# A change to a kernel

A Trainium2 kernel in raw Bass for eight cores. Each change is traced through the code before it is run; then its result is given, and at the end why.

## The inputs

From the reference program:

~~~python
D_MODEL = 1024
BATCH = 8
SEQ = 8192
DEPTH = 2
GRID_W = 64
CTX_LEN = 256
N_MIXERS = 2
EXPAND = 2
D_INNER = EXPAND * D_MODEL
CONV_WIDTH = 31
HEAD_DIM = 128
N_Q_HEADS = D_INNER // HEAD_DIM
N_KV_HEADS = N_Q_HEADS // 4
GROUP = N_Q_HEADS // N_KV_HEADS
KV_DIM = N_KV_HEADS * HEAD_DIM
ROPE_AXIS_DIM = HEAD_DIM // 2
ROPE_THETA = 10000.0
Q_BLOCK = 128
RMS_EPS = 1e-6
LN_EPS = 1e-5
kernel_name = "hybrid_conformer_gqa_prefix_dit"
def setup_inputs(seed: int = 0) -> dict:
    key = jax.random.key(seed)
    ks = jax.random.split(key, 32)
    f32 = jnp.float32
    D, E = D_MODEL, D_INNER
    def nrm(k, shape, scale):
        return jax.random.normal(k, shape, f32) * scale
    return {
        "x": nrm(ks[0], (BATCH, SEQ, D), 1.0),
        "c": nrm(ks[1], (BATCH, D), 1.0),
        "ctx": nrm(ks[2], (BATCH, CTX_LEN, D), 1.0),
        "c_ctx": nrm(ks[3], (D,), 1.0),
        "l0_norm_g": 1.0 + nrm(ks[4], (D,), 0.02),
        "l0_ada_w": nrm(ks[5], (D, 3 * D), D ** -0.5),
        "l0_ada_b": nrm(ks[6], (3 * D,), 0.01),
        "l0_w_in": nrm(ks[7], (D, 3 * E), D ** -0.5),
        "l0_b_in": nrm(ks[8], (3 * E,), 0.01),
        "l0_dw_w": nrm(ks[9], (CONV_WIDTH, E), CONV_WIDTH ** -0.5),
        "l0_dw_b": nrm(ks[10], (E,), 0.01),
        "l0_ln_g": 1.0 + nrm(ks[11], (E,), 0.02),
        "l0_ln_b": nrm(ks[12], (E,), 0.01),
        "l0_w_out": nrm(ks[13], (E, D), E ** -0.5),
        "l0_b_out": nrm(ks[14], (D,), 0.01),
        "l1_norm_g": 1.0 + nrm(ks[15], (D,), 0.02),
        "l1_ada_w": nrm(ks[16], (D, 3 * D), D ** -0.5),
        "l1_ada_b": nrm(ks[17], (3 * D,), 0.01),
        "l1_w_in": nrm(ks[18], (D, 2 * E + 2 * KV_DIM), D ** -0.5),
        "l1_q_norm_g": 1.0 + nrm(ks[19], (HEAD_DIM,), 0.02),
        "l1_k_norm_g": 1.0 + nrm(ks[20], (HEAD_DIM,), 0.02),
        "l1_w_out": nrm(ks[21], (E, D), E ** -0.5),
        "final_norm_g": 1.0 + nrm(ks[22], (D,), 0.02),
    }
~~~

## The kernel

This version passes the check below. Parts that the changes do not touch are left out, as marked.

~~~python
import contextlib
import numpy as np
import concourse.bass as bass
import concourse.mybir as mybir
from concourse.bass_utils import run_bass_kernel_spmd
F32 = mybir.dt.float32
BF16 = mybir.dt.bfloat16
ALU = mybir.AluOpType
AF = mybir.ActivationFunctionType
AX = mybir.AxisListType
D = 1024
E = 2048
NK = 8
NCH = 16
CW = 31
HALO = 15
WIN = 96
CTX = 256
NQH = 16
NKV = 4
KVD = 512
W1C = 2 * E + 2 * KVD
# ... lines 23 to 28 left out
class Buf:
    __slots__ = ("name", "last_write", "reads", "parts", "prev")
    def __init__(self, name=""):
        self.name = name
        self.last_write = None
        self.reads = {}
        self.parts = {}
        self.prev = {}
# ... lines 37 to 44 left out
class FW:
    def __init__(self, nc, stack):
        self.nc = nc
        self.sems = {}
        self.E = {}
        for e in ENGS:
            self.sems[f"tl_{e}"] = stack.enter_context(nc.semaphore(f"tl_{e}"))
            self.E[e] = EngState(e)
            for i in range(N_DMA_SEMS[e]):
                k = f"dq_{e}_{i}"
                self.sems[k] = stack.enter_context(nc.semaphore(k))
                self.E[e].dma_sems.append([k, 0])
    def _collect(self, eng, reads, writes, after=()):
# ... lines 58 to 108 left out
    def op(self, eng, name, kw, reads=(), writes=(), signal=True, args=(), also=None, first=False):
        fn = (lambda e, name=name, args=args, kw=kw: getattr(e, name)(*args, **kw))
        st = self.E[eng]
        waits = self._collect(eng, reads, writes, self._part(also, first, ()))
        if signal:
            st.n += 1
            ev = (f"tl_{eng}", st.n)
        else:
            assert eng == "tensor"
            ev = (f"tl_{eng}", st.n + 1)
        st.queue.append((waits, fn, (f"tl_{eng}", 1) if signal else None))
        self._post(ev, reads, writes)
        if also is not None:
            also.parts[ev[0]] = max(also.parts.get(ev[0], 0), ev[1])
        return ev
    def dma(self, eng, out, in_, reads=(), writes=(), after=(), also=None, first=False, **kw):
        st = self.E[eng]
        slot = st.dma_sems[st.dma_rr % len(st.dma_sems)]
        st.dma_rr += 1
        k = slot[0]
        waits = self._collect(eng, reads, writes, self._part(also if not writes else None, first, after.items() if after else ()))
        if slot[1] > 0 and st.seen.get(k, 0) < slot[1]:
            st.seen[k] = slot[1]
            waits.append((k, slot[1]))
        slot[1] += 16
        ev = (k, slot[1])
        st.queue.append((waits, (lambda e, o=out, i=in_, kw=kw: e.dma_start(out=o, in_=i, **kw)), (k, 16)))
        self._post(ev, reads, writes)
        if also is not None and not writes:
            also.parts[ev[0]] = max(also.parts.get(ev[0], 0), ev[1])
        return ev
# ... lines 140 to 179 left out
class Pool:
    def __init__(self, nc, stack, name, shape, dtype, n, psum=False):
        self.items = []
        for i in range(n):
            mk = nc.psum_tensor if psum else nc.sbuf_tensor
            t = stack.enter_context(mk(f"pl_{name}{i}", shape, dtype))
            self.items.append((t, Buf(f"{name}{i}")))
        self.i = 0
    def get(self):
        it = self.items[self.i % len(self.items)]
        self.i += 1
        return it
class Ring:
    def __init__(self, items):
        self.items = items
        self.i = 0
    def get(self):
        it = self.items[self.i % len(self.items)]
        self.i += 1
        return it
def build_program(L=SEQ):
    assert L % 512 == 0
    NKEY = CTX + L
    NKC = NKEY // 128
    nc = bass.Bass("TRN2", target_bir_lowering=False)
    def din(name, shape):
        return nc.dram_tensor(name, list(shape), F32, kind="ExternalInput").ap()
    x_d = din("x", [L, D]); c_d = din("c", [D]); ctx_d = din("ctx", [CTX, D]); cctx_d = din("c_ctx", [D])
    l0_norm_g = din("l0_norm_g", [D]); l0_ada_w = din("l0_ada_w", [D, 3 * D]); l0_ada_b = din("l0_ada_b", [3 * D])
    l0_w_in = din("l0_w_in", [D, 3 * E]); l0_b_in = din("l0_b_in", [3 * E]); l0_dw_w = din("l0_dw_w", [CW, E])
    l0_dw_b = din("l0_dw_b", [E]); l0_ln_g = din("l0_ln_g", [E]); l0_ln_b = din("l0_ln_b", [E])
    l0_w_out = din("l0_w_out", [E, D]); l0_b_out = din("l0_b_out", [D])
    l1_norm_g = din("l1_norm_g", [D]); l1_ada_w = din("l1_ada_w", [D, 3 * D]); l1_ada_b = din("l1_ada_b", [3 * D])
    l1_w_in = din("l1_w_in", [D, W1C]); l1_q_norm_g = din("l1_q_norm_g", [128]); l1_k_norm_g = din("l1_k_norm_g", [128])
    l1_w_out = din("l1_w_out", [E, D]); final_norm_g = din("final_norm_g", [D])
    ident_d = din("ident", [128, 128]); cos_d = din("rope_cos", [L, 64]); sin_d = din("rope_sin", [L, 64])
# ... lines 216 to 222 stand in the diff
    hT_d = dscr("hT0", [(CTX + L) // 128, 128, NK * 128], BF16)
    vC_d = dscr("vC", [NBCK * WIN + 32, E], BF16)
    vL_d = dscr("vL", [NBLK * WIN + 32, E], BF16)
    coC_d = dscr("coC", [NBCK * WIN, E], F32)
    coL_d = dscr("coL", [NBLK * WIN, E], F32)
    w1in_bf = dscr("w1in_bf", [128, NK, W1C], BF16)
    w1out_bf = dscr("w1out_bf", [128, NCH, D], BF16)
    modrow = dscr("modrow", [2, 2, 3 * D], F32)
    gbrow = dscr("gbrow", [2, D], F32)
    x1_d = dscr("x1", [L, D], F32)
    ctx1_d = dscr("ctx1", [CTX, D], F32)
    qT_d = dscr("qT", [NQH, 128, L], BF16)
    kT_d = dscr("kT", [NKV, 128, NKEY], BF16)
    V_d = dscr("V", [NKV, 128, NKC, 128], BF16)
    szT_d = dscr("szT", [NQH, 128, L], BF16)
    with contextlib.ExitStack() as top:
        fw = FW(nc, top)
        def T(stack, name, shape, dt):
            return stack.enter_context(nc.sbuf_tensor("sb_" + name, list(shape), dt))
        ident = T(top, "ident", [128, 128], F32); identb = T(top, "identb", [128, 128], BF16)
        onesb = T(top, "onesb", [128, 128], BF16)
        binc = T(top, "binc", [128, 3 * NCH], F32);
        mod1 = T(top, "mod1", [128, 2, 16], F32)
        mhalf = T(top, "mhalf", [128, 32], F32)
        Bc = Buf("consts")
        PSALL = top.enter_context(nc.psum_tensor("psall", [128, 4096], F32))
        PSW = [PSALL[:, i * 1024:(i + 1) * 1024] for i in range(4)]
        PS = [PSALL[:, i * 512:(i + 1) * 512] for i in range(8)]
        PB = [Buf(f"ps{i}") for i in range(8)]
        NTC = CTX // 128
        NTL = L // 128
        NBC = -(-CTX // WIN)
# ... lines 255 to 264 stand in the diff
            ebig = T(ph, "ebig", [CW, WIN + 128], BF16); Beb = Buf()
            hq_p = Pool(nc, ph, "hq", [128, NK, 128], BF16, 4)
            t1_p = Pool(nc, ph, "t1", [128, 512], F32, 2)
            th_p = Pool(nc, ph, "th", [128, 512], F32, 2)
            ta_p = Pool(nc, ph, "ta", [128, 512], F32, 2)
            vst_p = Pool(nc, ph, "vst0", [128, 512], BF16, 4)
            vsb_p = Pool(nc, ph, "vsb", [128, NBA, 128], BF16, 2)
            tz_p = Pool(nc, ph, "toep", [128, 128, WIN], BF16, 1)
            co_p = Pool(nc, ph, "cost", [128, NBA, 128], F32, 1)
# ... lines 274 to 282 stand in the diff
            gate_p = Pool(nc, ph, "gatef", [128, D], F32, 1)
            GA = [((PS[0], Buf()), (PS[1], Buf())), ((PS[2], Buf()), (PS[3], Buf()))]
            CV = [(PS[4], Buf()), (PS[5], Buf())]
            TG = [(PS[6], Buf()), (PS[7], Buf())]
            Bmr = [Buf(), Buf()]
# ... lines 288 to 293 stand in the diff
                xt, Bxt = xt_p.get()
                fw.dma("sync", xt[:, :], (x_d if kind else ctx_d)[i * 128:(i + 1) * 128, :], writes=[Bxt])
                return xt, Bxt
            def load_wq(q):
                wq, Bwq = wqs[q % 2], Bwqs[q % 2]
# ... lines 299 to 304 stand in the diff
            def f32v(t):
                return t[:, :, :].rearrange("p a b -> p (a b)").bitcast(F32) if t.dtype == BF16 else t[:, :, :].rearrange("p a b -> p (a b)")
            ada_in = ((l0_ada_w, l0_ada_b), (l1_ada_w, l1_ada_b))
            def ada_load(l, n, buf):
                t, Bt = buf
                v = f32v(t)[:, 0:4096].rearrange("p (k n) -> p k n", k=NK)
                fw.dma("sync", v, ada_in[l][0].rearrange("(p k) n -> p k n", k=NK)[:, :, n * 512:(n + 1) * 512], writes=[Bt])
                return v, Bt
            def ada_rows(l, n, ld, bank):
# ... lines 314 to 317 left out
                fw.dma("sync", ab[:, :], ada_in[l][1][n * 512:(n + 1) * 512].partition_broadcast(2), writes=[Bab])
                for k in range(NK):
                    fw.op("tensor", "matmul", dict(out=ps_[0:2, 0:512], lhsT=condT[:, :, k], rhs=v[:, k, :], start=(k == 0), stop=(k == NK - 1)),
                          reads=[Bt, Bcond], writes=[Bps], signal=(k == NK - 1))
# ... lines 322 to 353 left out
            def background():
# ... lines 355 to 363 left out
                fw.dma("sync", gate[0][:, :], modrow[0, 0, 2 * D:3 * D].partition_broadcast(128), reads=[Bmr[0]], writes=[gate[1]])
                ld = ada_load(1, 0, vsb_p.items[0])
                yield
                for n in range(6):
                    nld = ada_load(1, n + 1, vsb_p.items[(n + 1) % 2]) if n < 5 else None
                    yield
                    ada_rows(1, n, ld, CV[n % 2])
                    ld = nld
                    yield
                for i in range(4):
                    yield from fold(l0_w_out, w0out_bf[0], i, "vector", gate)
                gate = gate_p.get()
                fw.dma("sync", gate[0][:, :], modrow[0, 1, 2 * D:3 * D].partition_broadcast(128), reads=[Bmr[0]], writes=[gate[1]])
                for i in range(4):
                    yield from fold(l0_w_out, w0out_bf[1], i, "gpsimd", gate)
                ada_cols()
                fw.dma("sync", gate[0][:, :], modrow[1, 0, 2 * D:3 * D].partition_broadcast(128), reads=[Bmr[1]], writes=[gate[1]])
                yield
# ... lines 382 to 390 stand in the diff
            fw.dma("sync", craw[:, 0, :], c_d.rearrange("(p k) -> p k", k=NK), writes=[Bcond])
            fw.dma("sync", craw[:, 1, :], cctx_d.rearrange("(p k) -> p k", k=NK), writes=[], also=Bcond)
            abufs = [tz_p.items[0], vsb_p.items[0], vsb_p.items[1], co_p.items[0]]
# ... lines 394 to 396 left out
            fw.dma("sync", ident[:], ident_d, writes=[Bc])
            load_wq(0)
            fw.op("scalar", "activation", dict(out=condT[:], in_=craw[:], func=AF.Silu), reads=[Bcond], writes=[Bcond])
            fw.op("vector", "tensor_copy", dict(out=identb[:], in_=ident[:]), reads=[Bc], writes=[Bc])
            fw.op("vector", "memset", dict(ap=onesb[:], constant=1.0), writes=[Bc])
            fw.op("vector", "memset", dict(ap=mhalf[:, :], constant=-0.5), writes=[Bc])
# ... lines 403 to 407 left out
            fw.op("vector", "tensor_copy", dict(out=ebig[:, WIN:WIN + CW], in_=ident[0:CW, 0:CW]), reads=[Bc], writes=[Beb])
# ... lines 409 to 434 left out
            def front_b(ti):
                xt, Bxt, ss, Bss = xs[ti]
                xb, Bxb = xb_p.get()
# ... lines 438 to 442 left out
            def front_c(ti):
                xb, Bxb = xs.pop(ti)
                ho, Bho = hq_p.get()
# ... lines 446 to 453 left out
            def load_h(ti):
                h, Bh = hq_p.get()
                fw.dma("scalar", h[:].rearrange("p k t -> p (k t)"), hT_d[ti], reads=[Bht[ti]], writes=[Bh])
                return h, Bh
            def conv_steps(q, after):
                def load_v(cg):
                    v, Bv = vsb_p.items[0]
                    c0 = cg * 128
# ... lines 462 to 513 left out
            def glu_tail(p):
                th, Bth, ta, Bta, q, ti = p
# ... lines 516 to 524 left out
            bsteps = None
            bg = background()
            cst = casts()
            for q in range(4):
# ... lines 529 to 541 left out
                for ti in range(len(tiles)):
                    if q == 0:
                        if ti + 4 < len(tiles):
                            xs[ti + 4] = load_x(ti + 4)
                        if ti + 2 < len(tiles):
                            front_r(ti + 2)
                        next(bg, None)
                        if ti == len(tiles) - 2:
                            load_wq(1)
# ... lines 551 to 558 stand in the diff
                    (pg, Bpg), (pa, Bpa) = GA[ti % 2]
                    for (ps_, Bps, off) in ((pg, Bpg, 512), (pa, Bpa, 0)):
                        while q > 0 and acc >= 0.0:
                            step = next(bsteps, None)
# ... lines 563 to 565 left out
                        if q == 0 and off == 0 and ti + 1 < len(tiles):
                            hs[ti + 1] = front_c(ti + 1)
                        acc += PER_SLOT
                        for k in range(NK):
                            fw.op("tensor", "matmul", dict(out=ps_[:, :], lhsT=h[:, k, :], rhs=wqs[q % 2][:, k, off:off + 512], start=(k == 0), stop=(k == NK - 1)),
                                  reads=[Bh, Bwqs[q % 2][k // 2]], writes=[Bps], signal=(k == NK - 1))
# ... lines 572 to 576 left out
                    if q == 0 and ti + 2 < len(tiles):
                        front_b(ti + 2)
                    fw.op("vector", "tensor_tensor", dict(out=ta[:, :], in0=pa[:, :], in1=bag[:, 0:512], op=ALU.add), reads=[Bpa, Bbag], writes=[Bta])
                    tail = (th, Bth, ta, Bta, q, ti)
                    if q == 0 and ti + 3 < len(tiles):
                        front_a(ti + 3)
                glu_tail(tail)
                for g in (bg,) if q == 0 else (bsteps, cst) if q == 2 else (bsteps,):
                    for _ in g:
                        pass
                if q == 0:
                    Bco = co_p.items[0][1]
                    for b in Bch:
# ... lines 590 to 605 stand in the diff
            sl_p = Pool(nc, ph, "sl", [128, E], BF16, 2)
            sz_p = [(T(ph, f"szc{i}", [128, NCH, 512], BF16), [Buf() for _ in range(NCH)]) for i in range(2)]
            wg_p = Pool(nc, ph, "wgt", [128, NCH, 128], BF16, 2)
            xr_p = Pool(nc, ph, "xrc", [128, D], F32, 5)
            ZP = [(PS[0], Buf()), (PS[1], Buf())]
            TP = [(PS[2], Buf()), (PS[3], Buf())]
            OP = [(PS[4], Buf()), (PS[5], Buf())]
            XT = [(PS[6], Buf()), (PS[7], Buf())]
# ... lines 614 to 622 stand in the diff
            def set_gate(ci):
                fw.dma("sync", w0out[:], w0out_bf[ci], writes=[Bw0out])
                fw.dma("sync", gbo[:], gbrow[ci].partition_broadcast(128), writes=[Bg])
            blocks = [(0, 0, NTC)] + [(1, b * 4, 4) for b in range(NTL // 4)]
            def load_hz(bi):
                kind, j0, n = blocks[bi]
                hz, Bhz = hz_p.get()
                g0 = (NTC if kind else 0) + j0
                fw.dma("sync", hz[:, 0:n, :, :].rearrange("p j k t -> p j (k t)"), hT_d[g0:g0 + n].rearrange("j p f -> p j f"), writes=[Bhz])
                return hz, Bhz, n
            zc = [0]
            def z_step(c, hzs, szs):
                hz, Bhz, n = hzs
                sz, Bsz = szs
# ... lines 637 to 647 stand in the diff
                co, Bco = co_p.get(); xr, Bxr = xr_p.get()
                fw.dma("sync", co[:, :], (coL_d if kind else coC_d)[r0:r0 + 128, :], writes=[Bco])
                fw.dma("sync", xr[:, :], (x_d if kind else ctx_d)[r0:r0 + 128, :], writes=[Bxr])
                return dict(co=co, Bco=Bco, xr=xr, Bxr=Bxr, bi=bi, j=j, kind=kind, r0=r0)
            def ln_a(t):
# ... lines 653 to 658 left out
                fw.op("gpsimd", "tensor_tensor", dict(out=mv[:, 3:4], in0=mv[:, 2:3], in1=mhalf[:, 0:1], op=ALU.pow), reads=[Bmv, Bc], writes=[Bmv])
# ... lines 660 to 669 left out
            def tr(t, szs):
                sl, Bsl, j = t["sl"], t["Bsl"], t["j"]
                sz, Bsz = szs
# ... lines 673 to 703 left out
            def h_pre(t):
# ... lines 705 to 708 left out
                fw.op("gpsimd", "tensor_tensor", dict(out=ss[:, :], in0=ss[:, :], in1=mhalf[:, 0:1], op=ALU.pow), reads=[Bss, Bc], writes=[Bss])
                fw.op("vector", "tensor_scalar", dict(out=xn[:, :], in0=xr[:, :], scalar1=ss[:, 0:1], scalar2=None, op0=ALU.mult), reads=[Bxr, Bss], writes=[Bxn])
                t["xn"] = (xn, Bxn)
            def h_tr(t):
                xn, Bxn = t["xn"]
                ho, Bho = ho_p.get()
                ci = 1 - t["kind"]
                for half in range(2):
                    pt, Bpt = XT[half]
                    for kk in range(4):
                        k = half * 4 + kk
                        fw.op("tensor", "transpose", dict(out=pt[:, kk * 128:(kk + 1) * 128], in_=xn[:, k * 128:(k + 1) * 128], identity=ident[:, :]),
                              reads=[Bxn, Bc], writes=[Bpt], signal=(kk == 3))
                    for kk in range(4):
                        k = half * 4 + kk
# ... lines 724 to 742 stand in the diff
                    bi, j = seq[i]
                    n = blocks[bi][2]
                    if i + 2 < N:
                        T_[i + 2] = load_tile(*seq[i + 2])
# ... lines 747 to 760 stand in the diff
                    o_step(T_[i - 1])
                    if i < N and T_[i - 1]["kind"] != T_[i]["kind"]:
                        set_gate(0)
                if i + 1 < N:
                    ln_b(T_[i + 1])
                if 1 <= i <= N:
                    o_fin(T_[i - 1])
                    h_pre(T_[i - 1])
# ... lines 769 to 777 stand in the diff
            hs_p = Pool(nc, ph, "hs", [128, 20], F32, 3)
            cs_p = Pool(nc, ph, "cs", [128, 2, 64], F32, 3)
            tab_p = Pool(nc, ph, "tab", [128, 2, 2, 128], F32, 2)
            qr_p = Pool(nc, ph, "qr", [128, 20, 128], BF16, 2)
            qst_p = Pool(nc, ph, "qst", [128, 20, 256], BF16, 2)
            vst_p = Pool(nc, ph, "vst", [128, 4, KVD], BF16, 2)
            szst_p = Pool(nc, ph, "szst", [128, 4, 512], BF16, 2)
            QB = [(PS[i], Buf()) for i in range(3)]
            ZB = [(PS[3 + i], Buf()) for i in range(2)]
            RB = [(PS[5 + i], Buf()) for i in range(3)]
            qc = [0]
            zc = [0]
            blocks = [(0, CTX // 128, True, 0)] + [(b * 512, 4, False, CTX + b * 512) for b in range(L // 512)]
            def load_hT(bi):
                s0, n, is_ctx, key0 = blocks[bi]
                h, Bh = hT_p.get()
# ... lines 794 to 804 stand in the diff
                tab, Btab = tab_p.get()
                for w in range(2):
                    for g in range(2):
                        fw.op("gpsimd", "tensor_tensor", dict(out=tab[:, g, w, :].rearrange("p (a b i) -> p a b i", a=2, b=2), in0=G[:, g, :].rearrange("p (a b i) -> p a b i", a=2, b=2),
                                                              in1=cs[:, w, :].rearrange("p (a i) -> p a i", a=2).unsqueeze(2).to_broadcast([128, 2, 2, 32]), op=ALU.mult),
                              reads=[Bcs, BG], writes=[], also=Btab, first=(w == 0 and g == 0))
                tl["tab"] = (tab, Btab)
            def group(tl, g):
                h, Bh = tl["hT"]
                j = tl["j"]
# ... lines 815 to 822 stand in the diff
                    tl["first"] = False
                    fw.op("scalar", "activation", dict(out=scr[:, g * 4:(g + 1) * 4, :].rearrange("p h d -> p (h d)"), in_=pq[:, :], func=AF.Square),
                          reads=[Bpq], writes=[], also=Bscr, first=f)
                    fw.op("scalar", "copy", dict(out=qk[:, g * 4:(g + 1) * 4, :].rearrange("p h d -> p (h d)"), in_=pq[:, :]),
                          reads=[Bpq], writes=[], also=Bqk, first=f)
                else:
                    vst, Bvst = tl["vst"]
                    fw.op("scalar", "copy", dict(out=vst[:, j, :], in_=pq[:, :]), reads=[Bpq], writes=[], also=Bvst, first=(j == 0))
            def z_step(tl, i):
                h, Bh = tl["hT"]
                c = tl["j"] * 4 + i
                if i == 0:
                    tl["sz"] = szst_p.get()
                sz, Bsz = tl["sz"]
# ... lines 837 to 845 stand in the diff
                    fw.dma("gpsimd", szT_d[c - 3:c + 1, :, s0:s0 + 512].rearrange("c p t -> p c t"), sz[:, :, :], reads=[Bsz])
            def stats(tl):
                nh0 = tl["nh0"]
# ... lines 849 to 853 left out
                fw.op("gpsimd", "tensor_tensor", dict(out=hs[:, nh0:20], in0=hs[:, nh0:20], in1=mhalf[:, nh0:20], op=ALU.pow), reads=[Bhs, Bc], writes=[Bhs])
# ... lines 855 to 878 left out
            def turn(tl, gi):
# ... lines 880 to 883 left out
                for h in range(h0, h1):
                    fw.op("tensor", "transpose", dict(out=pv[:, (h - h0) * 128:(h - h0 + 1) * 128], in_=qr[:, h, :], identity=identb[:, :]),
                          reads=[Bqr, Bc], writes=[Bpt], signal=(h == h1 - 1))
# ... lines 887 to 892 left out
                t0, key0 = tl["t0"] - 128, tl["key0"] - 128
                if not tl["is_ctx"]:
                    fw.dma("gpsimd", qT_d[:, :, t0:t0 + 256].rearrange("h p t -> p h t"), qst[:, 0:16, :], reads=[Bqst])
                fw.dma("gpsimd", kT_d[:, :, key0:key0 + 256].rearrange("h p t -> p h t"), qst[:, 16:20, :], reads=[Bqst])
                if not tl["last"]:
                    return
                vst, Bvst = tl["vst"]
# ... lines 900 to 916 stand in the diff
                    rope(tiles[i - 1])
                old = tiles[i - 2] if i >= 2 else None
                og = ([2] if old["is_ctx"] else [0, 1, 2]) if old else []
                if i < N:
                    tl = tiles[i]
                    bi, j = tl["bi"], tl["j"]
                    if j == 0:
                        tl["vst"] = vst_p.get()
                        if bi >= 1 and bi + 1 < len(blocks):
                            hTs[bi + 1] = load_hT(bi + 1)
                    else:
                        tl["vst"] = tiles[i - 1]["vst"]
                    tl["qst"] = qst_p.get() if j % 2 == 0 else tiles[i - 1]["qst"]
                    if i + 1 < N and not tiles[i + 1]["is_ctx"] and "cs" not in tiles[i + 1]:
                        load_cs(tiles[i + 1])
                    tl["hT"] = hTs[bi]
                    tl["qk"] = qk_p.get()
                    tl["scr"] = scr_p.get()
                    if not tl["is_ctx"]:
                        tables(tl)
                        for gi in range(4):
                            group(tl, gi)
                            z_step(tl, gi)
# ... lines 940 to 947 left out
                else:
                    for gi in og:
                        turn(old, gi)
            fw.barrier()
            fw.flush()
        with contextlib.ExitStack() as ph:
            w1out = T(ph, "w1out", [128, NCH, D], BF16); Bwo = Buf()
            fng = T(ph, "fng", [128, D], F32); Bfn = Buf()
            kT_p = Pool(nc, ph, "kTh", [128, NKEY], BF16, 2)
            V_p = Pool(nc, ph, "Vh", [128, NKC, 128], BF16, 2)
# ... lines 958 to 963 left out
            w_p = [(T(ph, f"wblk{i}", [128, NQH, 512], BF16), [Buf() for _ in range(NQH)]) for i in range(2)]
            xr_p = Pool(nc, ph, "xr3", [128, D], F32, 3)
            junk = T(ph, "junk3", [128, D], BF16); Bjunk = Buf()
            ss_p = Pool(nc, ph, "ss3", [128, 1], F32, 3)
            scale = 128.0 ** -0.5
            NQB = L // 512
            NT3 = -(-NKC // 3)
            assert NT3 >= 4
            FILL0 = min(9, NT3 - 1)
            LAG = 2
# ... lines 974 to 982 stand in the diff
                qb, h = divmod(u, NQH)
                qblk, Bq = q_p.get(); szb, Bszb = szb_p.get()
                fw.dma("sync", qblk[:, :], qT_d[h, :, qb * 512:(qb + 1) * 512], writes=[Bq])
                fw.dma("sync", szb[:, :], szT_d[h, :, qb * 512:(qb + 1) * 512], writes=[Bszb])
                return qblk, Bq, szb, Bszb
# ... lines 988 to 997 left out
            def finish(qb, j):
                xr, Bxr = xrs.pop((qb, j))
                t0 = qb * 512 + j * 128
# ... lines 1001 to 1012 left out
            def proj_unit(h, qb, wb, Bwb, bank, Bbank):
# ... lines 1014 to 1017 left out
                for i in range(8):
# ... lines 1019 to 1030 left out
                    yield
            def make_unit(u, kv, qs, wb, Bwb):
                kTh, BkT, Vh, BV = kv
                qblk, Bq, szb, Bszb = qs
# ... lines 1035 to 1039 left out
                def s_stage(t):
                    st_, Bst_ = SB[srr[0] % 2]
                    srr[0] += 1
                    n = min(3, NKC - 3 * t)
                    for i in range(n):
# ... lines 1045 to 1051 stand in the diff
                    pts[t] = (pT, BpT)
                    if t == 1:
                        p0, Bp0 = pts[0]
# ... lines 1055 to 1063 left out
                def pv_stage(t):
                    pT, BpT = pts.pop(t)
                    n = min(3, NKC - 3 * t)
                    for i in range(n):
                        kc = 3 * t + i
                        fw.op("tensor", "matmul", dict(out=po[:, :], lhsT=Vh[:, kc, :], rhs=pT[:, i * 512:(i + 1) * 512],
                                                       start=(kc == 0), stop=(kc == NKC - 1)),
                              reads=[BV, BpT], writes=[Bpo], signal=(i == n - 1))
# ... lines 1072 to 1074 left out
                def den_stage():
                    fw.op("tensor", "matmul", dict(out=po[:, :], lhsT=onesb[:, :], rhs=acc[:, 0:512], start=True, stop=True),
                          reads=[Bc, Bacc], writes=[Bpo])
                    rden, Brd = rden_p.get()
                    fw.op("vector", "reciprocal", dict(out=rden[:, :], in_=po[:, :]), reads=[Bpo], writes=[Brd])
                    fw.op("vector", "tensor_tensor", dict(out=wb[:, h, :], in0=osb[:, :], in1=rden[:, :], op=ALU.mult),
# ... lines 1081 to 1088 stand in the diff
            nkv = None
            wb, Bwb = w_p[0]
            wprev = None
            for u in range(NU):
# ... lines 1093 to 1098 left out
                cur = make_unit(u, kv, qs.pop(u), wb, Bwb)
# ... lines 1100 to 1162 left out
def kernel(**inputs):
    x = np.asarray(inputs["x"])
    B, L, _ = x.shape
# ... lines 1166 to 1172 left out
~~~

## The check

Each version is built for the chip and then run in the instruction-level simulator with its race detector on. The run must end, and the outputs must be finite and agree with the reference within bounds. A version can fail by a data race, a semaphore race, a deadlock, NaN or inf, wrong values, a read of memory that it has not written, or a refusal by the build. The simulator fills memory that was never written with NaN and refuses most reads of bytes that still belong to an earlier tile.

## Change 1, to the kernel above

~~~diff
--- before.py
+++ after.py
@@ -216,7 +216,7 @@
     out_d = nc.dram_tensor("out", [L, D], F32, kind="ExternalOutput").ap()
     def dscr(name, shape, dt):
         return nc.dram_tensor(name, list(shape), dt).ap()
-    w0z_bf = dscr("w0z_bf", [128, NK, E], BF16)
+    sz0_d = dscr("sz0", [1 + L // 512, 128, NCH, 512], BF16)
     w0out_bf = dscr("w0out_bf", [2, 128, NCH, D], BF16)
     NBCK, NBLK = -(-CTX // WIN), -(-L // WIN)
     hT1_d = dscr("hT1", [(CTX + L) // 128, 128, NK * 128], BF16)
@@ -255,10 +255,13 @@
         NBL = -(-L // WIN)
         NB = NBC + NBL
         NBA = max(NB, 64)
+        wqs = [T(top, f"wq{i}", [128, NK, 1024], BF16) for i in range(2)]
+        hzb = [T(top, f"hzb{i}", [128, 4, NK, 128], BF16) for i in range(2)]
+        PRE = [16, 14] + [6 if b < 12 else 0 for b in range(2, 1 + L // 512)]
+        Bh1 = [Buf() for _ in range((CTX + L) // 128)]
         with contextlib.ExitStack() as ph:
             stage = Pool(nc, ph, "stage", [48, 128], F32, 2)
             craw = T(ph, "craw", [128, 2, NK], F32); condT = T(ph, "condT", [128, 2, NK], F32); Bcond = Buf()
-            wqs = [T(ph, f"wq{i}", [128, NK, 1024], BF16) for i in range(2)]
             Bwqs = [[Buf() for _ in range(NK // 2)] for _ in range(2)]
             bag = T(ph, "bag", [128, 1024], F32); Bbag = Buf()
             dwb = T(ph, "dwb", [CW, E], BF16); Bdw = Buf()
@@ -274,9 +277,11 @@
             dwbb_p = Pool(nc, ph, "dwbb", [128, 128], F32, 2)
             xt_v = wqs[1][:, :, :].rearrange("p k n -> p (k n)").bitcast(F32)
             xt_p = Ring([(xt_v[:, i * D:(i + 1) * D], Bwqs[1][i]) for i in range(4)])
-            jk = T(ph, "jk", [128, D], BF16); Bjk = Buf()
-            xb_p = Pool(nc, ph, "xb", [128, D], BF16, 3)
-            gm_b = T(ph, "gmb", [128, D], F32); sh_b = T(ph, "shb", [128, D], F32); Bgm = Buf()
+            xj = hzb[0][:, :, :, :].rearrange("p j k t -> p j (k t)")
+            xb_p = Ring([(xj[:, i, :], Buf()) for i in range(3)])
+            jk = xj[:, 3, :]; Bjk = Buf()
+            gms = hzb[1][:, :, :, :].rearrange("p j k t -> p (j k t)").bitcast(F32)
+            gm_b = gms[:, 0:D]; sh_b = gms[:, D:2 * D]; Bgm = Buf()
             ssq = Pool(nc, ph, "ssq", [128, 1], F32, 4)
             row_p = Pool(nc, ph, "row", [2, 512], F32, 1)
             ab_p = Pool(nc, ph, "abr", [2, 512], F32, 2)
@@ -288,6 +293,7 @@
             Bch = [Buf(), Buf()]
             tiles = [(0, i) for i in range(NTC)] + [(1, i) for i in range(NTL)]
             Bht = [Buf() for _ in tiles]
+            HB = [[Bjk] + [b for _, b in xb_p.items], [Bgm]]
             Bz0 = Buf()
             def load_x(ti):
                 kind, i = tiles[ti]
@@ -299,6 +305,10 @@
                 for k in range(NK):
                     fw.dma("gpsimd", wq[:, k, :].rearrange("p (s n) -> p s n", s=2), l0_w_in[k * 128:(k + 1) * 128, 0:2 * E].rearrange("p (s n) -> p s n", s=2)[:, :, q * 512:(q + 1) * 512],
                            writes=[] if k % 2 else [Bwq[k // 2]], also=Bwq[k // 2] if k % 2 else None)
+            def load_wz(i, ks):
+                for k in ks:
+                    fw.dma("gpsimd", wqs[i][:, k, :], l0_w_in[k * 128:(k + 1) * 128, 2 * E + i * 1024:2 * E + (i + 1) * 1024],
+                           writes=[] if k % 2 else [Bwqs[i][k // 2]], also=Bwqs[i][k // 2] if k % 2 else None)
             def load_bag(q):
                 fw.dma("sync", bag[:, 0:512], l0_b_in[q * 512:(q + 1) * 512].partition_broadcast(128), writes=[Bbag])
                 fw.dma("sync", bag[:, 512:1024], l0_b_in[E + q * 512:E + (q + 1) * 512].partition_broadcast(128), writes=[], also=Bbag)
@@ -382,9 +392,6 @@
                 for i in range(4):
                     yield from fold(l1_w_out, w1out_bf, i, "gpsimd", gate)
             def casts():
-                for k in range(NK):
-                    fw.dma("gpsimd", w0z_bf[:, k, :], l0_w_in[k * 128:(k + 1) * 128, 2 * E:3 * E])
-                    yield
                 for k in range(NK):
                     fw.dma("gpsimd", w1in_bf[:, k, :], l1_w_in[k * 128:(k + 1) * 128, :])
                     yield
@@ -551,8 +558,11 @@
                     else:
                         if ti + 2 < len(tiles):
                             hs[ti + 2] = load_h(ti + 2)
-                        if q < 3 and ti == 6:
-                            load_wq(q + 1)
+                        if ti == 6:
+                            if q < 3:
+                                load_wq(q + 1)
+                            else:
+                                load_wz(0, range(NK))
                         if q < 3 and ti % 3 == 0:
                             next(cst, None)
                     h, Bh = hs.pop(ti)
@@ -590,16 +600,56 @@
                         for k, v in [*b.reads.items()] + ([b.last_write] if b.last_write else []):
                             Bco.reads[k] = max(Bco.reads.get(k, 0), v)
                 bsteps = conv_steps(q, done)
-            for _ in bsteps:
+            zblocks = [(0, NTC)] + [(NTC + b * 4, 4) for b in range(NTL // 4)]
+            NZ = min(12, len(zblocks))
+            ZT = [GA[0][0], GA[0][1], GA[1][0], GA[1][1]]
+            zn = [0]
+            def z_load(bi, slot):
+                g0, n = zblocks[bi]
+                Bs = HB[slot]
+                fw.dma("gpsimd", hzb[slot][:, 0:n, :, :].rearrange("p j k t -> p j (k t)"), hT_d[g0:g0 + n].rearrange("j p f -> p j f"),
+                       reads=[Bht[g] for g in range(g0, g0 + n)], writes=Bs)
+                return hzb[slot], Bs[0], n
+            def z_early(bi, c, h):
+                hz, Bhz, n = h
+                pz, Bpz = ZT[zn[0] % 4]
+                zn[0] += 1
+                for k in range(NK):
+                    fw.op("tensor", "matmul", dict(out=pz[:, 0:n * 128].rearrange("p (j t) -> p j t", t=128), lhsT=wqs[c // 8][:, k, (c % 8) * 128:(c % 8 + 1) * 128], rhs=hz[:, 0:n, k, :],
+                                                   start=(k == 0), stop=(k == NK - 1)),
+                          reads=[Bwqs[c // 8][k // 2], Bhz], writes=[Bpz], signal=(k == NK - 1))
+                st_, Bst_ = vst_p.get()
+                fw.op("scalar", "activation", dict(out=st_[:, 0:n * 128], in_=pz[:, 0:n * 128], func=AF.Silu, bias=binc[:, 2 * NCH + c:2 * NCH + c + 1]),
+                      reads=[Bpz, Bc], writes=[Bst_])
+                fw.dma("scalar", sz0_d[bi, :, c, 0:n * 128], st_[:, 0:n * 128], reads=[Bst_])
+            def z_all():
+                order = list(range(2, NZ)) + [0, 1]
+                h = {order[0]: z_load(order[0], 0), order[1]: z_load(order[1], 1)}
+                load_wz(1, range(0, 2))
+                for p, bi in enumerate(order):
+                    hh = h.pop(bi)
+                    for c in range(PRE[bi]):
+                        z_early(bi, c, hh)
+                        yield
+                    if p + 2 < len(order):
+                        h[order[p + 2]] = z_load(order[p + 2], p % 2)
+                    if 1 <= p <= 3:
+                        load_wz(1, range(2 * p, 2 * p + 2))
+            zs = z_all()
+            for i, _ in enumerate(bsteps):
+                g = i % 50
+                for _ in range(2 if g in (24, 25) else 1 if g % 4 == 1 else 0):
+                    next(zs, None)
+            for _ in zs:
                 pass
             fw.barrier()
             fw.flush()
         with contextlib.ExitStack() as ph:
-            w0z = T(ph, "w0z", [128, NK, E], BF16); Bwz = [Buf() for _ in range(4)]
+            Bwz = [Buf() for _ in range(2)]
             w0out = T(ph, "w0out", [128, NCH, D], BF16); Bw0out = Buf()
             lngb = T(ph, "lngb", [128, E], F32); lnbb = T(ph, "lnbb", [128, E], F32); Bln = Buf()
             gbo = T(ph, "gbo_b", [128, D], F32); Bg = Buf()
-            hz_p = Pool(nc, ph, "hz", [128, 4, NK, 128], BF16, 2)
+            hz_p = Ring([(t, Buf()) for t in hzb])
             co_p = Pool(nc, ph, "col", [128, E], F32, 3)
             st_p = Pool(nc, ph, "bst", [128, 4, 6], F32, 2)
             mv_p = Pool(nc, ph, "mv", [128, 4], F32, 3)
@@ -614,9 +664,6 @@
             xn_p = Pool(nc, ph, "xn", [128, D], F32, 2)
             ss_p = Pool(nc, ph, "ssc", [128, 1], F32, 3)
             ho_p = Pool(nc, ph, "hoc", [128, NK, 128], BF16, 2)
-            def load_wz():
-                for i in range(4):
-                    fw.dma("sync", w0z[:, :, i * 512:(i + 1) * 512], w0z_bf[:, :, i * 512:(i + 1) * 512], writes=[Bwz[i]])
             def load_ln():
                 fw.dma("sync", lngb[:], l0_ln_g.partition_broadcast(128), writes=[Bln])
                 fw.dma("sync", lnbb[:], l0_ln_b.partition_broadcast(128), writes=[], also=Bln)
@@ -637,11 +684,16 @@
                 pz, Bpz = ZP[zc[0] % 2]
                 zc[0] += 1
                 for k in range(NK):
-                    fw.op("tensor", "matmul", dict(out=pz[:, 0:n * 128].rearrange("p (j t) -> p j t", t=128), lhsT=w0z[:, k, c * 128:(c + 1) * 128], rhs=hz[:, 0:n, k, :],
+                    fw.op("tensor", "matmul", dict(out=pz[:, 0:n * 128].rearrange("p (j t) -> p j t", t=128), lhsT=wqs[c // 8][:, k, (c % 8) * 128:(c % 8 + 1) * 128], rhs=hz[:, 0:n, k, :],
                                                    start=(k == 0), stop=(k == NK - 1)),
-                          reads=[Bwz[c // 4], Bhz], writes=[Bpz], signal=(k == NK - 1))
+                          reads=[Bwz[c // 8], Bhz], writes=[Bpz], signal=(k == NK - 1))
                 fw.op("scalar", "activation", dict(out=sz[:, c, 0:n * 128], in_=pz[:, 0:n * 128], func=AF.Silu, bias=binc[:, 2 * NCH + c:2 * NCH + c + 1]),
                       reads=[Bpz, Bc], writes=[Bsz[c]])
+            def load_sz(bi):
+                n, m = blocks[bi][2], PRE[bi]
+                if m:
+                    sz, Bsz = sz_p[bi % 2]
+                    fw.dma("sync", sz[:, 0:m, 0:n * 128], sz0_d[bi, :, 0:m, 0:n * 128], writes=Bsz[0:m])
             def load_tile(bi, j):
                 kind, j0, n = blocks[bi]
                 r0 = (j0 + j) * 128
@@ -724,19 +776,26 @@
                         fw.op("scalar", "activation", dict(out=ho[:, k, :], in_=pt[:, kk * 128:(kk + 1) * 128], func=AF.Identity, scale=mod1[:, ci, 8 + k:9 + k], bias=mod1[:, ci, k:k + 1]),
                               reads=[Bpt, Bc], writes=[], also=Bho, first=(k == 0))
                 g = t["r0"] // 128 + (NTC if t["kind"] else 0)
-                fw.dma("gpsimd", hT1_d[g], ho[:].rearrange("p k t -> p (k t)"), reads=[Bho])
+                fw.dma("gpsimd", hT1_d[g], ho[:].rearrange("p k t -> p (k t)"), reads=[Bho], writes=[Bh1[g]])
+            def w1_prefetch():
+                for i, (c0, c1) in enumerate(((2048, 3072), (0, 1024))):
+                    fw.dma("sync", wqs[i][:, :, :], w1in_bf[:, :, c0:c1], writes=[Bwz[i]])
+                for i in range(2):
+                    g0, n = ((0, NTC), (NTC, 4))[i]
+                    fw.dma("sync", hzb[i][:, 0:n, :, :].rearrange("p j k t -> p j (k t)"), hT1_d[g0:g0 + n].rearrange("j p f -> p j f"),
+                           reads=Bh1[g0:g0 + n], writes=[hz_p.items[i][1]])
             seq = [(bi, j) for bi, (kind, j0, n) in enumerate(blocks) for j in range(n)]
             N = len(seq)
             T_ = {}
-            hz = {0: load_hz(0)}
-            load_wz()
+            hz = {0: None}
             T_[0] = load_tile(*seq[0])
             load_ln()
             hz[1] = load_hz(1)
+            load_sz(0)
+            set_gate(1)
             T_[1] = load_tile(*seq[1])
-            set_gate(1)
-            for c in range(NCH):
-                z_step(c, hz[0], sz_p[0])
+            load_sz(1)
+            hz[2] = load_hz(2)
             ln_a(T_[0]); ln_b(T_[0])
             for i in range(N + 2):
                 if i < N:
@@ -747,14 +806,18 @@
                     if i + 1 < N:
                         ln_a(T_[i + 1])
                     if bi + 1 < len(blocks):
-                        per = NCH // n
-                        for c in range(j * per, (j + 1) * per):
+                        cs = list(range(PRE[bi + 1], NCH))
+                        for c in cs[j * len(cs) // n:(j + 1) * len(cs) // n]:
                             z_step(c, hz[bi + 1], sz_p[(bi + 1) % 2])
                         if j == n - 1:
-                            hz.pop(bi)
-                            if bi + 2 < len(blocks):
-                                hz[bi + 2] = load_hz(bi + 2)
+                            hz.pop(bi + 1)
+                            if bi + 3 < len(blocks):
+                                hz[bi + 3] = load_hz(bi + 3)
+                            if bi + 1 == len(blocks) - 1:
+                                w1_prefetch()
                     tr(T_[i], sz_p[bi % 2])
+                    if j == n - 1 and bi + 2 < len(blocks):
+                        load_sz(bi + 2)
                 if i >= 2:
                     h_tr(T_.pop(i - 2))
                 if 1 <= i <= N:
@@ -769,9 +832,19 @@
             fw.barrier()
             fw.flush()
         with contextlib.ExitStack() as ph:
-            w1in = T(ph, "w1in", [128, NK, W1C], BF16); Bw1 = [Buf() for _ in range(4)]
+            w1b = T(ph, "w1in", [128, NK, 3072], BF16); Bw1 = [Buf() for _ in range(5)]
+            def w1(k, c0, c1):
+                if c0 < 1024:
+                    return wqs[1][:, k, c0:c1]
+                if c0 < 2048:
+                    return w1b[:, k, c0 - 1024:c1 - 1024]
+                if c0 < 3072:
+                    return wqs[0][:, k, c0 - 2048:c1 - 2048]
+                return w1b[:, k, c0 - 2048:c1 - 2048]
+            def w1_bufs(c0):
+                return [] if c0 < 1024 or 2048 <= c0 < 3072 else [Bw1[0]] if c0 < 2048 else [Bw1[1 + (c0 - 3072) // 512]]
             G = T(ph, "gqk", [128, 2, 128], F32); BG = Buf()
-            hT_p = Pool(nc, ph, "hT2", [128, 4, NK, 128], BF16, 2)
+            hT_p = Ring([(t, Buf()) for t in hzb])
             qk_p = Pool(nc, ph, "qk", [128, 20, 128], F32, 2)
             scr_p = Pool(nc, ph, "scr", [128, 20, 128], F32, 2)
             rb_p = Pool(nc, ph, "rb", [128, 20, 128], F32, 1)
@@ -794,11 +867,11 @@
                 g0 = key0 // 128
                 fw.dma("sync", h[:, 0:n, :, :].rearrange("p j k t -> p j (k t)"), hT1_d[g0:g0 + n].rearrange("j p f -> p j f"), writes=[Bh])
                 return h, Bh
-            def load_cs(tl):
+            def load_cs(tl, eng="sync"):
                 cs, Bcs = cs_p.get()
                 t0 = tl["t0"]
-                fw.dma("sync", cs[:, 0, :], cos_d[t0:t0 + 128, :], writes=[Bcs])
-                fw.dma("sync", cs[:, 1, :], sin_d[t0:t0 + 128, :], writes=[], also=Bcs)
+                fw.dma(eng, cs[:, 0, :], cos_d[t0:t0 + 128, :], writes=[Bcs])
+                fw.dma(eng, cs[:, 1, :], sin_d[t0:t0 + 128, :], writes=[], also=Bcs)
                 tl["cs"] = (cs, Bcs)
             def tables(tl):
                 cs, Bcs = tl["cs"]
@@ -815,8 +888,8 @@
                 pq, Bpq = QB[qc[0] % 3]
                 qc[0] += 1
                 for k in range(NK):
-                    fw.op("tensor", "matmul", dict(out=pq[:, :], lhsT=h[:, j, k, :], rhs=w1in[:, k, g * 512:(g + 1) * 512], start=(k == 0), stop=(k == NK - 1)),
-                          reads=[Bh] + Bw1, writes=[Bpq], signal=(k == NK - 1))
+                    fw.op("tensor", "matmul", dict(out=pq[:, :], lhsT=h[:, j, k, :], rhs=w1(k, g * 512, (g + 1) * 512), start=(k == 0), stop=(k == NK - 1)),
+                          reads=[Bh] + w1_bufs(g * 512), writes=[Bpq], signal=(k == NK - 1))
                 if g < 5:
                     qk, Bqk = tl["qk"]; scr, Bscr = tl["scr"]
                     f = tl["first"]
@@ -837,9 +910,9 @@
                 pz, Bpz = ZB[zc[0] % 2]
                 zc[0] += 1
                 for k in range(NK):
-                    fw.op("tensor", "matmul", dict(out=pz[:, :].rearrange("p (j t) -> p j t", t=128), lhsT=w1in[:, k, 3072 + c * 128:3072 + (c + 1) * 128], rhs=h[:, :, k, :],
+                    fw.op("tensor", "matmul", dict(out=pz[:, :].rearrange("p (j t) -> p j t", t=128), lhsT=w1(k, 3072 + c * 128, 3072 + (c + 1) * 128), rhs=h[:, :, k, :],
                                                    start=(k == 0), stop=(k == NK - 1)),
-                          reads=[Bh] + Bw1, writes=[Bpz], signal=(k == NK - 1))
+                          reads=[Bh] + w1_bufs(3072 + c * 128), writes=[Bpz], signal=(k == NK - 1))
                 fw.op("scalar", "activation", dict(out=sz[:, i, :], in_=pz[:, :], func=AF.Silu), reads=[Bpz], writes=[], also=Bsz, first=(i == 0))
                 if i == 3:
                     s0 = tl["t0"] - tl["j"] * 128
@@ -900,17 +973,17 @@
                 kc0 = tl["key0"] // 128 - j
                 for h in range(NKV):
                     fw.dma("gpsimd", V_d[h, :, kc0:kc0 + j + 1, :], vst[:, 0:j + 1, h * 128:(h + 1) * 128], reads=[Bvst])
-            hTs = {0: load_hT(0)}
-            for i, (c0, c1) in enumerate(((2048, 3072), (0, 1024), (1024, 2048), (3072, W1C))):
-                fw.dma("sync", w1in[:, :, c0:c1], w1in_bf[:, :, c0:c1], writes=[Bw1[i]])
-            hTs[1] = load_hT(1)
-            fw.dma("sync", G[:, 0, :], l1_q_norm_g.partition_broadcast(128), writes=[BG])
-            fw.dma("sync", G[:, 1, :], l1_k_norm_g.partition_broadcast(128), writes=[], also=BG)
+            hTs = {i: (*hT_p.get(), blocks[i][1])[0:2] for i in range(2)}
+            for i, (c0, c1) in ((1, (3072, 3584)), (0, (1024, 2048)), (2, (3584, 4096)), (3, (4096, 4608)), (4, (4608, 5120))):
+                o = 1024 if c0 < 2048 else 2048
+                fw.dma("sync", w1b[:, :, c0 - o:c1 - o], w1in_bf[:, :, c0:c1], writes=[Bw1[i]])
+            fw.dma("scalar", G[:, 0, :], l1_q_norm_g.partition_broadcast(128), writes=[BG])
+            fw.dma("scalar", G[:, 1, :], l1_k_norm_g.partition_broadcast(128), writes=[], also=BG)
             tiles = []
             for bi, (s0, n, is_ctx, key0) in enumerate(blocks):
                 for j in range(n):
                     tiles.append(dict(bi=bi, j=j, last=(j == n - 1), is_ctx=is_ctx, t0=s0 + j * 128, key0=key0 + j * 128, nh0=16 if is_ctx else 0, first=True))
-            load_cs(tiles[CTX // 128])
+            load_cs(tiles[CTX // 128], "scalar")
             N = len(tiles)
             for i in range(N + 2):
                 if 1 <= i <= N:
@@ -974,9 +1047,12 @@
             SB = [(PSALL[:, 0:1536], Buf()), (PSALL[:, 1536:3072], Buf())]
             OB = [(PS[6], Buf()), (PS[7], Buf())]
             srr = [0]
+            KS = 9 * 128
+            kv_r = Ring([((kT_p.items[i][0], [Buf(), Buf()]), V_p.items[i]) for i in range(2)])
             def load_kv(hk):
-                kTh, BkT = kT_p.get(); Vh, BV = V_p.get()
-                fw.dma("sync", kTh[:, :], kT_d[hk], writes=[BkT])
+                (kTh, BkT), (Vh, BV) = kv_r.get()
+                fw.dma("sync", kTh[:, 0:KS], kT_d[hk, :, 0:KS], writes=[BkT[0]])
+                fw.dma("sync", kTh[:, KS:NKEY], kT_d[hk, :, KS:NKEY], writes=[BkT[1]])
                 fw.dma("sync", Vh[:, :, :], V_d[hk], writes=[BV])
                 return kTh, BkT, Vh, BV
             def load_q(u):
@@ -1045,7 +1121,7 @@
                         kc = 3 * t + i
                         fw.op("tensor", "matmul", dict(out=st_[:, i * 512:(i + 1) * 512], lhsT=kTh[:, kc * 128:(kc + 1) * 128], rhs=qblk[:, :],
                                                        start=True, stop=True),
-                              reads=[BkT, Bq], writes=[Bst_], signal=(i == n - 1))
+                              reads=[BkT[0 if kc < 9 else 1], Bq], writes=[Bst_], signal=(i == n - 1))
                     pT, BpT = p_p.get()
                     fw.op("scalar", "activation", dict(out=pT[:, 0:n * 512], in_=st_[:, 0:n * 512], func=AF.Exp, scale=scale),
                           reads=[Bst_], writes=[BpT])
@@ -1081,8 +1157,9 @@
                           reads=[Bo, Brd], writes=[Bwb[h]])
                 return s_stage, pv_stage, den_stage
             NU = NQB * NQH
+            qs = {0: load_q(0)}
             kv = load_kv(0)
-            qs = {0: load_q(0), 1: load_q(1)}
+            qs[1] = load_q(1)
             fw.dma("sync", w1out[:], w1out_bf, writes=[Bwo])
             fw.dma("sync", fng[:], final_norm_g.partition_broadcast(128), writes=[Bfn])
             prev = None
~~~

### Trace

1. Hunks in order.
 - `w0z_bf` becomes `sz0_d`, [17, 128, 16, 512] at L = 8192.
 - `wqs` (two [128, 8, 1024] BF16) and `hzb` (two [128, 4, 8, 128] BF16) move to `top`. `PRE` and `Bh1` are new.
 - `xb`, `jk`, `gm_b` and `sh_b` become views of `hzb`, grouped in `HB`.
 - `load_wz(i, ks)` fills `wqs` with the z columns, and the `w0z` casts go.
 - `z_load`, `z_early` and `z_all` use banks 0-3 through `GA`, plus `vst_p` and `sz0_d`.
 - Phase 2 drops `w0z` and `hz`, and adds `load_sz` and `w1_prefetch`.
 - Phase 3 splits `w1in` into `w1b` plus `wqs`, and `hT_p` reuses `hzb`.
 - Phase 4 splits the `kTh` load at 1152 keys and reorders `load_q(0)`.

2. `HB` aliasing. Slot 0 holds `xb` 0..2 and `jk`, four rows of 1024 BF16, which is `hzb[0]` exactly. `gm_b` and `sh_b` take 2 x 4096 B = 8192 B, which is `hzb[1]` exactly. Could `z_load` overwrite an xb still being read? `writes=Bs` names all four Bufs of slot 0 and `Bgm` for slot 1. Later readers register on `Bs[0]`, and the next load names it again. Those accesses are ordered.

3. Weights for the early z. At q = 3, ti = 6, `load_wz(0, range(NK))` writes `wqs[0]` while q = 3 reads `wqs[1]`. Its per-pair Bufs carry the q = 2 readers. `load_wz(1, ...)` is issued in pairs: k 0-1 at the start, then 2-3, 4-5 and 6-7 at p = 1, 2, 3. The order is 2..11, 0, 1, and blocks 2..11 use c < 6, so only `wqs[0]`. Block 0 reaches c = 8 at p = 10, after all pairs are issued, with `reads=[Bwqs[c // 8][k // 2], Bhz]`. The F32 to BF16 cast is issued from gpsimd, where the Trainium skill's DMA page puts casts.

4. Slots in `z_all`. p = 0 uses slot 0 and p = 1 slot 1. After p = 0, `z_load(order[2], 0)` waits for the matmuls that read `Bjk`. The last load is at p = 9, block 1 into slot 1, and position 11 reads slot 1. PRE is 6 exactly for b in 2..11, equal to NZ = 12, so every prefix that `load_sz` reads has been written. Block 0 has n = 2 and columns 0:256 on both sides. `ZT` keeps the GA Bufs, so evacuation by ScalarE and the next matmul into the bank are ordered.

5. Phase 2, first trips. `hz[1]` takes item 0 and `hz[2]` item 1. At bi = 0, `cs` is [14, 15], one channel for each j. At j = 1 block 1 is popped and block 3 goes to item 0, block 1's slot. At bi = 1, `cs` has ten entries, cut 2, 3, 2, 3. At bi = 11, PRE[12] = 0 gives sixteen, four per tile. At bi = 15, j = 3, the z of block 16 is issued, then `w1_prefetch` runs.

6. Does `w1_prefetch` destroy live weights? It writes `Bwz[i]` and `hz_p.items[i][1]`, on which the z matmuls register reads. bi = 16 issues no z. Its sources `hT1_d` 0..5 carry `writes=[Bh1[g]]` from `h_tr`, issued many tiles earlier. The body of `tr`, with its reads of `sz`, is left out. `load_sz(bi + 2)` follows `tr` of the last tile and names `Bsz[0:m]`.

7. Phase 3 indexing. g = 0, 1 read `wqs[1]`, which holds 0:1024. g = 2, 3 read `w1b` 0:1024, holding 1024:2048. g = 4, 5 read `wqs[0]`, holding 2048:3072. z columns 3072..5119 map to `w1b` 1024..3071, loaded with o = 2048. `w1_bufs(3072 + c * 128)` gives Bufs 1..4 of five. `hT_p` has been taken twice, so block 2 goes to item 0. The indices agree.

8. Space. The new permanent tiles take 2 x 16384 + 2 x 8192 = 49152 B per partition.
 - Phase 1 gives up wqs 32768, jk 2048, xb 6144 and gm/sh 8192, which is 49152, so no growth.
 - Phase 2 gives up w0z 32768 and hz 16384, so no growth. Its total, all pools printed, is: new top tiles 49152, w0out 32768, lngb and lnbb 16384, gbo 4096, co 24576, bst 192, mv 48, sl 8192, sz 32768, wg 8192, xr 20480, xn 8192, ss 12, ho 4096, making 209148. The older top tiles add 512 + 256 + 256 + 192 + 128 + 128 = 1472. The sum is 210620, below about 208 KiB.
 - Phase 3 gives up 32768 of w1in and 16384 of hT, so no growth.
 - Phase 4 gives up nothing, yet `T(top, ...)` keeps the 49152 B allocated there.

9. Does phase 4 still fit at L = 8192? NKEY = 8448 and NKC = 66. Printed tiles:
 - `w1out` 16 x 1024 x 2 = 32768
 - `fng` 4096
 - `kTh` 8448 x 2 x 2 = 33792
 - `Vh` 66 x 128 x 2 x 2 = 33792
 - `w_p` 16 x 512 x 2 x 2 = 32768
 - `xr3` 12288, `junk3` 2048, `ss3` 12

 These make 151564. Adding 1472 and 49152 gives 202188. The Trainium skill's SBUF page gives 224 KiB active less 16 KiB of descriptor scratch, about 208 KiB. That leaves about 10,600 B.

10. What must go into those 10,600 B or so? Lines 958 to 963 are left out, so exact counts are unseen, but their use bounds them below. `load_q(0)` and `load_q(1)` are both held before any use, so two `qblk` and two `szb` of 512 BF16 take 4096 B. `pT[:, 0:n * 512]` with n = 3 is 3072 B in BF16. With LAG = 2 and `p0` still read at t = 1, at least two are needed, 6144 B. That makes 10240. `acc[:, 0:512]`, `osb[:, :]` and `rden[:, :]` each hold 512 columns, at least 1024 B apiece, 3072 more. The floor of 13312 exceeds that by about 2,700 B, and three pT buffers or float32 `osb`/`rden` would widen the gap. The total is at least 215500 B against about 212,800.

11. Could the hunks free something in phase 4? The `kTh` change wraps the same two tiles in `kv_r` and allocates nothing new. The `with` block of phase 4 sits inside `top`, so `wqs` and `hzb` are still held. Nothing printed releases them.

12. Rest of phase 4. KS = 1152 is 9 chunks, and `BkT[0 if kc < 9 else 1]` matches the load split. `load_q(0)` before `load_kv(0)` only changes queue order.

13. Weighing. The ordering and index questions of steps 2 to 7 closed on printed lines. The space sum for the attention phase does not close: 48 KiB of tiles with no use there remain resident, and the minimum total passes the usable size. It would be met at allocation, before any instruction is simulated. The remaining doubt is whether the allocator enforces the 16 KiB reserve and how large the unseen pools are. The forecast is a refusal by the build for lack of SBUF space.

Verdict before the run: the build refuses it (chance of passing: 17 in 100).

### Result

The version was refused by the build.

~~~text
AssertionError: ran out of SBUF while allocating tensor sb_wblk0 (dt.bfloat16[128, 16, 512]); need 16384B, have 14752B (base=214592, top=229344)
  line 1245, in kernel: _CACHE[key] = build_program(L)
  line 1037, in build_program: w_p = [(T(ph, f"wblk{i}", [128, NQH, 512], BF16), [Buf() for _ in range(NQH)]) for i in range(2)]
  line 241, in T: return stack.enter_context(nc.sbuf_tensor("sb_" + name, list(shape), dt))
~~~

## Trying a fix

Steps 8, 9 and 11 found it: `sb_wblk0` needs 16384 B and has 229344 - 214592 = 14752 B, because `T(top, ...)` holds 49152 B of `wqs` and `hzb` through attention. A stack closed before that phase must own them; phases 1 to 3 still share them.

~~~diff
--- before.py
+++ after.py
@@ -256,6 +256,7 @@
         NB = NBC + NBL
         NBA = max(NB, 64)
-        wqs = [T(top, f"wq{i}", [128, NK, 1024], BF16) for i in range(2)]
-        hzb = [T(top, f"hzb{i}", [128, 4, NK, 128], BF16) for i in range(2)]
+        mid = top.enter_context(contextlib.ExitStack())
+        wqs = [T(mid, f"wq{i}", [128, NK, 1024], BF16) for i in range(2)]
+        hzb = [T(mid, f"hzb{i}", [128, 4, NK, 128], BF16) for i in range(2)]
         PRE = [16, 14] + [6 if b < 12 else 0 for b in range(2, 1 + L // 512)]
         Bh1 = [Buf() for _ in range((CTX + L) // 128)]
@@ -1024,4 +1025,5 @@
             fw.barrier()
             fw.flush()
+        mid.close()
         with contextlib.ExitStack() as ph:
             w1out = T(ph, "w1out", [128, NCH, D], BF16); Bwo = Buf()
~~~

Closing `mid` moves the base at `sb_wblk0` to 165440. Two `wblk` tiles, `xr3`, `junk3` and `ss3` add about 47200, giving about 212640 against 229344. The close follows phase 3's `fw.barrier()` and `fw.flush()`, so the reused bytes are ordered like those of other phases. No printed SBUF tile joins `top` after `hzb`. The remaining risk is a race or wrong value in the reordered z work, never simulated so far; the trace makes it unlikely. Chance of passing: 83 in 100.

The patched version passed the check.

The run confirms that closing `mid` before attention lets the phase fit, and that the change as patched gives correct outputs; it was not run on a chip. It does not confirm the forecast's totals, since a pass prints no `base`. The patch cures the fault, adds no wait and gives up nothing. One limit stays: at L = 1024, `z_all` would reach block 0's c = 8 before `load_wz(1, ...)` has been issued for k 2 to 7.

## Why change 1 failed

The rule is the allocator's. The message shows that a tensor must fit between `base` and `top`. That a tile counts until the stack that owns it is closed is borne out by the patched version, which differs only in closing `mid` before attention. Before the change each phase's `ph` owned its own weights and activations, so they were gone when attention opened its tiles. The build refuses this version, so no program exists and nothing reaches a chip.

The trace in hindsight. Steps 8 to 11 decided it, and their space finding holds. Step 13 overstates one point: it says that the ordering questions of steps 2 to 7 closed on printed lines, while step 6 had noted that the body of `tr`, with its reads of `sz`, is left out. The refusal does not depend on it. Step 10 rested on left-out lines 958 to 963, using a floor of 13312 B for unseen tiles. Its margin of about 2,700 B was far below the real overflow: with both `wblk` tiles, `xr3` and `junk3` the phase would reach 261696, which is 32352 over `top`, before `ss3`. Its limit of about 208 KiB is the skill page's usable size. The message prints `top` as 229344, and 229344 - 16384 = 212960 would come close to it if `base` starts above the 16 KiB reserve, which the message does not show. Without that reserve, the floor of 215500 alone would not have reached `top`. The result settles step 13's doubt about the unseen pools: they were large enough to overflow. The patched version's pass agrees with the ordering and index findings of steps 2 to 7 for the length checked.

To carry over. When tiles move from a phase's stack to one that spans the whole kernel, add up every later phase too, especially one that neither uses them nor gives up buffers of the same size.
